# A change to a kernel

A Trainium2 kernel in raw Bass. Each change is traced through the code before it is run; then its result is given, and at the end why.

## The inputs

From the reference program:

~~~python
D_MODEL = 1024
BATCH = 1
SEQ = 256
DEPTH = 1
GRID_W = 64
CTX_LEN = 256
MLA_HEADS = 8
MLA_NOPE = 64
MLA_ROPE = 32
MLA_QK = MLA_NOPE + MLA_ROPE
MLA_V = 64
Q_LORA = 384
KV_LORA = 256
NA_HEADS = 8
NA_DIM = 64
NA_WIN_H = 8
NA_WIN_W = 16
MIX_WIDTH = MLA_HEADS * MLA_V + NA_HEADS * NA_DIM
Q_COLS = Q_LORA + NA_HEADS * NA_DIM
KV_COLS = KV_LORA + MLA_ROPE + 2 * NA_HEADS * NA_DIM
N_GROUPS = 4
EXPERTS_PER_GROUP = 4
N_EXPERTS = N_GROUPS * EXPERTS_PER_GROUP
TOP_K_IN_GROUP = 2
D_EXPERT = 512
Q_BLOCK = 128
ROPE_THETA = 10000.0
NORM_EPS = 1e-6
MASK_VALUE = -1e30
CHUNK = 64
D_MIX = D_MODEL
HEAD_DIM = 64
N_HEADS_A = 8
N_HEADS_B = 8
D_A = N_HEADS_A * HEAD_DIM
D_B = N_HEADS_B * HEAD_DIM
SG_BLOCK = 128
D_FF = 2816
CONV_W = 3
EPS = 1e-6
D_IN = 2 * D_A + 3 * D_B + N_HEADS_B
_drawn_inputs = setup_inputs
def setup_inputs(seed=0):
    out = dict(first_inputs(seed))
    for name, value in second_inputs(seed + 1).items():
        if name != "x":
            out[name + "_2"] = value
    return out
def setup_inputs(seed=0):
    import zlib
    import numpy as np
    out = dict(_drawn_inputs(seed))
    spreads = {}
    factors = {'b_mod': 2.728,
     'norm_attn_g': 8.0,
     'norm_ffn_g': 4.956,
     'q_a_norm_g': 8.0,
     'kv_a_norm_g': 8.0,
     'na_rel_bias': 4.467,
     'b_router_group': 8.0,
     'b_router_expert': 8.0,
     'norm_mix_g_2': 3.508,
     'sg_ln_g_2': 7.938,
     'norm_ffn_g_2': 11.191,
     'b_conv_2': 22.955,
     'norm_final_g_2': 21.554,
     'sg_b_2': 3.254}
    for name, (base, spread) in spreads.items():
        noise = np.random.default_rng([zlib.crc32(name.encode()), seed]).standard_normal(out[name].shape)
        drawn = base * np.exp(spread * noise) if base else spread * noise
        out[name] = __import__('jax').numpy.asarray(drawn.astype(out[name].dtype))
    for name, factor in factors.items():
        out[name] = (out[name] * factor).astype(out[name].dtype)
    return out
~~~

## The kernel

This version passes the check below. Parts that the changes do not touch are left out, as marked.

~~~python
from contextlib import ExitStack
import concourse.bass as bass
from concourse import mybir
P = 128
T = 256
D = 1024
KD = D // P
NT = T // P
H = 8
HD = 64
QK = 96
NOPE, ROPE = 64, 32
QL, KVL = 384, 256
GRID_W = 64
NE, NG, EG = 16, 4, 4
FE = 512
# ... lines 17 to 25 left out
SLOTS = 6
SLOT = 4096
CAP = 64
NPAIR = NE // 2
# ... lines 30 to 33 left out
L_MOE = 21
L_IN2 = L_MOE + 3 * NE
# ... lines 36 to 41 left out
def slot_of(n):
    if n < L_MOE:
        return (3, 4, 5, 2,  3, 4, 5, 3, 4, 5, 3,  4, 5, 3, 4, 5, 3, 4, 5,  3, 4)[n]
    if n < L_IN2:
        return (3, 4, 5, 0, 1, 2)[(n - L_MOE) % 6]
    if n < L_UP:
        return (3, 4, 5, 2, 3,  4, 5)[n - L_IN2]
    if n < L_DOWN:
        return 2 + (n - L_UP) % 2
    return (4, 5, 3, 2, 4, 5)[n - L_DOWN]
def last_in_slot(n):
    before = [m for m in range(n) if slot_of(m) == slot_of(n)]
    return before[-1] if before else None
def landed_count(n):
    first = L_IN2 if n >= L_IN2 else 0
    return 16 * sum(1 for m in range(first, n + 1) if slot_of(m) == slot_of(n))
# ... lines 58 to 67 left out
CON, NCON = columns([("upper", 128), ("ones", 128), ("pick", 2), ("pick8", 8), ("pick20", 20), ("ident", 128), ("tri", 128),
                     ("namask", 64), ("same", 128), ("turn", 128), ("rot", 128), ("cos", T), ("sin", T), ("desc", 4),
                     ("iota", 64)])
# ... lines 71 to 85 left out
OUT_BANK = [[0, 1, 2, 0, 1, 2, 0, 1], [6, 7, 0, 1, 2, 3, 6, 0]]
# ... lines 87 to 89 left out
def chunks(prod, loads, narrow):
    out = []
    for n, (kind, i, _e) in enumerate(prod):
        if kind in narrow:
            first, cols = narrow[kind]
            out.append((loads[kind], 0, KD, first + i * cols, cols, n))
        elif kind in loads and i == 0:
# ... lines 97 to 108 left out
def chunks_after(chunk, n):
    return [c + 4 for c in chunks_of(chunk, n) if chunk[c + 4][5] is not None]
def strip_index(c):
    return sum(1 for m in range(c) if CHUNK2[m][5] is not None and PROD2[CHUNK2[m][5]][0] in STRIPS2)
# ... lines 113 to 119 left out
def nope_rows(h):
    return slice(NOPE * (h % 2), NOPE * (h % 2) + NOPE)
# ... lines 122 to 126 left out
def block_pair_kernel(nc, xT_d, ctxT_d, vec_d, row_d, con_d, w_mod, w_in, w_uq, w_ukv, bias_d, w_out,
                      wr_d, w_gate, w_up, w_down, w_in2, wf_d, sgw_d, w_out2, w_up2, w_down2, gfin_d, out_d):
    with ExitStack() as ctx:
        def sb(name, shape):
            return ctx.enter_context(nc.sbuf_tensor(name, shape, F32))
        def sem(name):
            return ctx.enter_context(nc.semaphore(name))
        banks = [ctx.enter_context(nc.psum_tensor(f"banks{i}", [P, 2, 512], F32)) for i in range(4)]
        bank = [banks[i // 2][:, i % 2, :] for i in range(8)]
        with ExitStack() as first:
            def sb_first(name, shape):
                return first.enter_context(nc.sbuf_tensor(name, shape, F32))
            ring = sb_first("ring", [P, SLOTS, SLOT])
# ... lines 140 to 143 left out
        with ExitStack() as early:
            def sb_early(name, shape):
                return early.enter_context(nc.sbuf_tensor(name, shape, F32R))
            sb_early("below_slot_2", [P, 2, SLOT])
            hT_lo = sb_early("hT_lo", [P, KD, 2 * T])
            sb_early("below_big", [P, 3 * SLOT + 2 * KD * T])
            hT_hi = sb_early("hT_hi", [P, KD, 2 * T])
        def sb_r(name, shape):
            return ctx.enter_context(nc.sbuf_tensor(name, shape, F32R))
        w_hi = sb_r("w_hi", [P, 2, 2, 1024])
        w_lo = sb_r("w_lo", [P, 2, 2, 1024])
        sb_r("over_slots_2_to_5", [P, 4, SLOT])
# ... lines 156 to 178 left out
        small = sb("small", [P, 16, 32])
        posm = sb("posm", [P, 2 * NE])
        turns_f = sb("turns_f", [P, 3])
        tiny = sb("tiny", [P, 16])
        turns_i = ctx.enter_context(nc.sbuf_tensor("turns_i", [P, 2], mybir.dt.int32))
# ... lines 184 to 189 left out
        outtok = ring[:, 2, 0:2048].rearrange("p (q n) -> p q n", n=D)
# ... lines 191 to 198 left out
        pick_t = arena[:, 0:2048].rearrange("p (q e s) -> p q e s", q=NT, s=CAP)
        pick_w = arena[:, 2048:2304].rearrange("p (q e s) -> p q e s", q=NT, s=CAP)
        place = arena[:, 4096:6400].rearrange("p (i t) -> p i t", t=T)
        ysb = arena[:, 6400:7424]
        xs = att[:, 0:2, :].rearrange("p a (k s) -> p (a k) s", s=2 * CAP)
        hid = att[:, 2, :]
        hidT = att[:, 3, :].rearrange("p (f s) -> p f s", s=2 * CAP)
# ... lines 206 to 229 left out
        upper = con[:, CON["upper"]:CON["upper"] + P]
        upper_ones = con[:, CON["upper"]:CON["upper"] + 2 * P]
        ones = con[:, CON["ones"]:CON["ones"] + P]
# ... lines 233 to 235 left out
        iota = con[:, CON["iota"]:CON["iota"] + CAP]
# ... lines 237 to 243 left out
        def chunk_src(chunk, c):
            load, k, nk, col, cols, _ = chunk[c]
            width = {L_QL: QL, L_KVL: 288}.get(load, 512)
            w = ring[:, slot_of(load), 0:KD * width].rearrange("p (k n) -> p k n", k=KD)
            return w[:, k:k + nk, col:col + cols]
        def chunk_part(part, chunk, c):
            _, _, nk, _, cols, _ = chunk[c]
            return part[:, (c % 4) // 2, c % 2, 0:nk * cols].rearrange("p (k n) -> p k n", k=nk)
        def granule(part, j, half):
            return part[:, j % 2, half, :].rearrange("p (k n) -> p k n", n=P)
        def up_half_of(j, half):
            w = ring[:, 2 + j // 2, :].rearrange("p (k g n) -> p k g n", k=KD, g=2)
            return w[:, :, half, (j % 2) * P:(j % 2 + 1) * P]
        def down_half_of(d, half):
            at = (2 * (d % 2) + half) * D
            return ring[:, slot_of(L_DOWN + d // 2), at:at + D]
        mix_lo = (hT_lo[:, :, 0:T], hid_hi[:, 0:KD, :])
        mix_hi = (h2_hi, hid_lo[:, 10:10 + KD, :])
        gated = lnt
        def v_(name, i, n=1):
            return vec[:, VEC[name] + i:VEC[name] + i + n]
        landed = [sem(f"landed{i}") for i in range(SLOTS)]
        used = sem("used")
        landed2 = {i: sem(f"landed2_{i}") for i in range(2, SLOTS)}
        mod_streamed, mod_copied, mod_picked = sem("mod_streamed"), sem("mod_copied"), sem("mod_picked")
        mod_first = sem("mod_first")
        in_x, in_ctx, in_vec, in_con, in_row = sem("in_x"), sem("in_ctx"), sem("in_vec"), sem("in_con"), sem("in_row")
        in_sg, in_bias = sem("in_sg"), sem("in_bias")
        silu_c = sem("silu_c")
        vstep, astep = sem("vstep"), sem("astep")
# ... lines 274 to 293 left out
        wr_scaled, tok_sq, tok_inv = sem("wr_scaled"), sem("tok_sq"), sem("tok_inv")
        logits, ediff, eexp = sem("logits"), sem("ediff"), sem("eexp")
        comb_done, counted, turns_ready = sem("comb_done"), sem("counted"), sem("turns_ready")
        tok_t, tok_a = sem("tok_t"), sem("tok_a")
        picked_t, posm_moved = sem("picked_t"), sem("posm_moved")
# ... lines 299 to 305 stand in the diff
        sg_zero, ln_var, ln_std, vn_done, sg_mm, sg_done = (sem("sg_zero"), sem("ln_var"), sem("ln_std"),
                                                            sem("vn_done"), sem("sg_mm"), sem("sg_done"))
        sg_t, sg_a, sg_d = sem("sg_t"), sem("sg_a"), sem("sg_d")
        proj2_out, resid2 = sem("proj2_out"), sem("resid2")
        wide_hi, wide_lo = sem("wide_hi"), sem("wide_lo")
# ... lines 311 to 319 left out
        def through(n):
# ... lines 321 to 332 left out
            if n < L_MOE:
# ... lines 334 to 358 left out
        def _(sp):
            def issue(n, src, cols=SLOT):
                prev = last_in_slot(n)
                if prev is not None and not L_MOE <= prev < L_IN2:
                    sp.wait_ge(*through(prev))
                sp.dma_start(ring[:, slot_of(n), 0:cols], src).then_inc(
                    (landed2 if n >= L_IN2 else landed)[slot_of(n)], 16)
# ... lines 366 to 368 left out
            sp.dma_start(xT[:, :, :], xT_d).then_inc(in_x, 16)
            for n in range(4):
                issue(n, w_mod[n])
            sp.dma_start(ctxT, ctxT_d).then_inc(in_ctx, 16)
            issue(L_QL, *w_in_part("ql"))
            issue(L_KVL, *w_in_part("kvl"))
            sp.dma_start(con[:, CON_FIRST:NCON], con_d[:, CON_FIRST:NCON]).then_inc(in_rest, 16)
            issue(L_NAQ, *w_in_part("naq"))
            sp.dma_start(row[:, :], row_d.broadcast_to([P, NROW])).then_inc(in_row, 16)
            sp.dma_start(wr[:, :, :], wr_d).then_inc(in_row, 16)
            issue(L_NAK, *w_in_part("nak"))
            issue(L_NAV, *w_in_part("nav"))
            issue(L_UQ, w_uq, 3 * 768)
            issue(L_UKV, w_ukv, 2 * 1024)
            for n in range(4, N_MOD):
                issue(L_MOD2 + n - 4, w_mod[n])
# ... lines 385 to 410 stand in the diff
            for e in range(2):
                issue(L_UP + e, w_up2[e])
            with sp.Fori(0, (N_UP - 1) // 2 - 1) as i:
                for e in range(2):
                    sp.wait_ge(wide_lo, i * 8 + (4 * e + 4))
                    sp.dma_start(ring[:, slot_of(L_UP + e), :], w_up2[i * 2 + (2 + e)]
                                 ).then_inc(landed2[slot_of(L_UP + e)], 16)
# ... lines 418 to 421 left out
            for q in range(NT):
                for half in range(2):
                    cols = slice(half * 512, (half + 1) * 512)
                    sp.wait_ge(row_out, 2 * q + half + 1)
                    sp.dma_start(out_d[q * P:(q + 1) * P, cols], outtok[:, q, cols]).then_inc(out_done, 16)
            sp.wait_ge(out_done, 16 * 2 * NT)
        @block.gpsimd
        def _(pool):
            def rope_rows(h):
                return slice(32 * rope_group(h), 32 * rope_group(h) + 32)
            pool.wait_ge(shifted_lo, 2 * KD)
            pool.wait_ge(kr_done, 1)
            for h in range(4):
                nc.gpsimd.tensor_copy(kT[rope_rows(h), h:H:4, :],
                                      kr[rope_rows(h), :].unsqueeze(1).broadcast_to([32, 2, 512]))
# ... lines 437 to 441 left out
            for half in range(2):
# ... lines 443 to 449 left out
                nc.gpsimd.tensor_tensor(b, b, namask.unsqueeze(1).broadcast_to([P, 32, GRID_W]),
# ... lines 451 to 460 left out
            nc.gpsimd.tensor_tensor(nck0[:, :, :], nck[:, :, 0:P], tri.unsqueeze(1).broadcast_to([P, H, P]),
                                    ALU.add).then_inc(nck_done, 1)
            pool.wait_ge(nck_done, 1)
            nc.gpsimd.tensor_tensor(nck[:, :, P:T], nck[:, :, P:T], tri.unsqueeze(1).broadcast_to([P, H, P]),
                                    ALU.add).then_inc(nck_done, 1)
            pool.wait_ge(ATT[1]["scores"], len(UNITS2))
            pool.dma_start(g_row, gfin_d.broadcast_to([P, D])).then_inc(in_gfin, 16)
        @block.scalar
        def _(act):
# ... lines 470 to 488 left out
            def chunk_to_hi(stage, chunk, c):
                load = chunk[c][0]
                if c == 0 or chunk[c - 1][0] != load:
                    act.wait_ge((landed2 if load >= L_IN2 else landed)[slot_of(load)], landed_count(load))
                nc.scalar.activation(chunk_part(w_hi, chunk, c), chunk_src(chunk, c), ACT.Copy
                                     ).then_inc(chunk_hi[stage], 1)
# ... lines 495 to 577 left out
            def exps(units, A, s):
                _, h, q, nk = units[s]
# ... lines 580 to 585 left out
            def turn_copy(units, A, s):
                _, h, q, nk = units[s]
# ... lines 588 to 630 left out
            nc.scalar.activation(small[:, 0:2, 0:20], small[:, 0:2, 0:20], ACT.Exp).then_inc(eexp, 1)
            prefetch(ACT.Silu)
            act.wait_ge(turns_ready, 1)
            windows = act.value_load(turns_i[0:1, 0:1], min_val=1, max_val=T // CAP)
            with act.Fori(0, windows) as w:
                def inputs(p):
                    act.wait_ge(gathered, p)
                    for k in range(4):
# ... lines 639 to 652 stand in the diff
                with act.Fori(0, NPAIR - 1) as i:
# ... lines 654 to 660 stand in the diff
                act.wait_ge(resid_m, k + 1)
                nc.scalar.activation(sq[:, k, :], xT[:, k, :], ACT.Square).then_inc(squared, 1)
            act.wait_ge(var, NORM_STEP[2] + 1)
            nc.scalar.activation(rs[:, 0:4], rs[:, 0:4], ACT.Sqrt).then_inc(std, 1)
            for c in range(2, 4):
# ... lines 666 to 706 left out
            nc.scalar.activation(small[:, 6, 0:16], small[:, 6, 0:16], ACT.Sqrt).then_inc(ln_std, 1)
# ... lines 708 to 710 left out
            link(nc.scalar.activation(small[:, 1, 0:16], small[:, 1, 0:16], ACT.Exp))
            nc.scalar.activation(small[:, 1, 0:16], small[:, 1, 0:16], ACT.Ln, bias=1.0).then_inc(f_ln, 1)
# ... lines 713 to 736 left out
            def down_hi(d, half):
                if d % 2 == 0 and half == 0:
                    act.wait_ge(landed2[slot_of(L_DOWN + d // 2)], landed_count(L_DOWN + d // 2))
# ... lines 740 to 743 left out
            def after_out2(m):
# ... lines 745 to 747 left out
                elif m < 6:
                    if m == 4:
                        act.wait_ge(landed2[slot_of(L_UP)], landed_count(L_UP))
# ... lines 751 to 757 left out
            def pair(i, j, first=False, last=False):
                b = j % 2
                for half in range(2):
# ... lines 761 to 763 left out
                    else:
                        if b == 0 and half == 0:
                            act.wait_ge(landed2[3 - j // 2], i * 16 + landed_count(L_UP + 1 + j // 2))
# ... lines 767 to 799 left out
        def _(pe):
            def slot(n, k):
                return ring[:, slot_of(n), 0:SLOT // k * k].rearrange("p (k n) -> p k n", k=k)
            def arrive(n):
                pe.wait_ge((landed2 if n >= L_IN2 else landed)[slot_of(n)], landed_count(n))
            def mod_stream(n, b, row=0, first=True, final=True):
                arrive(n)
                w = slot(n, KD)
# ... lines 808 to 820 left out
            def square_sum(part):
                pe.wait_ge(squares[0], part + 1)
                at = slice(part * T, (part + 1) * T)
                for k in range(KD):
                    last = nc.tensor.matmul(bank[7][:, at], ones, hT[:, k, at], start=(k == 0), stop=(k == KD - 1))
# ... lines 826 to 839 left out
            def latent_sums():
                pe.wait_ge(lat_sq, 1)
                for k in range(3):
                    last = nc.tensor.matmul(bank[4][:, 0:T], ones, attf[:, k * T:(k + 1) * T],
                                            start=(k == 0), stop=(k == 2))
                last.then_inc(lat_ss, 1)
                for k in range(2):
                    last = nc.tensor.matmul(bank[5][:, :], ones, attf[:, 768 + 512 * k:1280 + 512 * k],
# ... lines 848 to 850 left out
            def tile_product(stage, chunk, c, dst, x_hi, x_lo, hi_done, lo_done, passes=range(3)):
                pe.wait_ge(chunk_hi[stage], c + 1)
                for n in passes:
                    part, x, done = ((w_hi, x_hi, hi_done), (w_lo, x_hi, None), (w_hi, x_lo, lo_done))[n]
                    if part is w_lo:
                        pe.wait_ge(chunk_lo[stage], c + 1)
                    for k in range(KD):
                        if done is not None:
                            pe.wait_ge(done[0], done[1] + k + 1)
                        last = nc.tensor.matmul(dst, chunk_part(part, chunk, c)[:, k, :], x[:, k, :],
                                                start=(part is w_hi and x is x_hi and k == 0),
                                                stop=(x is x_lo and k == KD - 1))
                return last
            def rope_keys(dst, shift):
                pe.wait_ge(normed, NORMED[0] + 2 * KD)
                w = ring[:, slot_of(L_KVL), 0:KD * 288].rearrange("p (k n) -> p k n", k=KD)
# ... lines 867 to 875 left out
            def strip_product(stage, chunk, cs_, dst, x_hi, x_lo, release=None, ks=range(KD)):
                for k in ks:
                    c = cs_[k // 2]
                    if k % 2 == 0:
                        pe.wait_ge(chunk_hi[stage], c + 1)
                        pe.wait_ge(chunk_lo[stage], c + 1)
# ... lines 882 to 887 left out
                    if release is not None and k % 2 == 1 and k < KD - 1:
                        last.then_inc(release, 1)
                return last
            for n, (kind, i, _e) in enumerate(PROD):
# ... lines 892 to 901 left out
                elif kind in ("ql", "kvl", "naq", "nak"):
                    c = chunks_of(CHUNK1, n)[0]
                    cols = T if kind in ("ql", "naq") else 2 * T
                    first = {0: 0, 3: KD}.get(n)
                    last = tile_product(0, CHUNK1, c, dst[:, 0:cols], hT_hi[:, :, 0:cols], hT_lo[:, :, 0:cols],
                                        None if first is None else (shifted, first),
                                        None if first is None else (shifted_lo, first))
# ... lines 909 to 911 left out
                elif kind in ("uq", "ur"):
# ... lines 913 to 915 left out
                    w = ring[:, slot_of(L_UQ), 0:2304].rearrange("p (k n) -> p k n", k=3)
# ... lines 917 to 920 left out
                elif kind == "kn":
                    w = ring[:, slot_of(L_UKV), 0:2048].rearrange("p (k n) -> p k n", k=2)
# ... lines 923 to 925 left out
                elif kind == "vm":
                    w = ring[:, slot_of(L_UKV), 0:2048].rearrange("p (k n) -> p k n", k=2)
# ... lines 928 to 983 left out
            def pair_scores(s):
# ... lines 985 to 987 left out
                for e in range(2):
                    if a == 0:
                        lhs, rhs = qT[:, 2 * hp + e, q * P:(q + 1) * P], kT[:, 2 * hp + e, :]
                    else:
                        rows = slice(HD * e, HD * (e + 1))
# ... lines 993 to 1021 left out
            def out_part(stage, chunk, c, m, ks):
                high, low = chunk_part(w_hi, chunk, c + m), chunk_part(w_lo, chunk, c + m)
                dst = bank[OUT_BANK[stage][m]][:, 0:T]
                for k in ks:
                    nc.tensor.matmul(dst, high[:, k, :], mix_hi[stage][:, k, :], start=(k == 0), stop=False)
                    nc.tensor.matmul(dst, low[:, k, :], mix_hi[stage][:, k, :], start=False, stop=False)
                    last = nc.tensor.matmul(dst, high[:, k, :], mix_lo[stage][:, k, :], start=False, stop=(k == KD - 1))
                return last
            def out_split(stage, c, m):
                pe.wait_ge(chunk_hi[stage], c + m + 1)
                pe.wait_ge(chunk_lo[stage], c + m + 1)
            def out_bank_free(stage, m, freed):
                before = [n for n in range(m) if OUT_BANK[stage][n] == OUT_BANK[stage][m]]
                if before:
                    pe.wait_ge(freed, before[-1] + 1)
# ... lines 1037 to 1044 left out
            def router(k, cols, weights, moving):
                g = 32 * (k % 4)
                return nc.tensor.matmul(bank[3][g:g + 32, cols], weights[:, k, :], moving, start=(k < 4), stop=(k >= 4),
# ... lines 1048 to 1074 left out
            for m in range(KD):
# ... lines 1076 to 1079 left out
                if m == 1:
                    pe.wait_ge(in_row, 32)
                    pe.wait_ge(wr_scaled, 1)
                    for k in range(KD):
                        router(k, slice(T, T + 1), wr, mod[:, 24 + k, 0:1])
                if m >= 2:
                    turn_x(m - 2)
                if m == 5:
                    for k in range(4):
                        router(k, slice(0, T), wr_x, xT[:, k, :])
            turn_x(6)
            for k in range(4, 7):
                router(k, slice(0, T), wr_x, xT[:, k, :])
            pe.wait_ge(resid, KD)
            router(7, slice(0, T), wr_x, xT[:, 7, :]).then_inc(logits_part, 1)
            turn_x(7)
            def norm_sum(r, meanwhile=lambda: None):
# ... lines 1097 to 1108 left out
                for c in order:
                    dst = (bank[6 + (c < NT)][:, (c % NT) * P:(c % NT + 1) * P] if r == 2
                           else sums[:, T + c * P:T + (c + 1) * P])
                    last = nc.tensor.matmul(dst, rs[:, c:c + 1].broadcast_to([P, P]), ident, start=True, stop=True)
# ... lines 1113 to 1116 left out
                nc.tensor.matmul(bank[3][:, 288 + 32 * q:308 + 32 * q], logit_parts[:, q * P:(q + 1) * P], pick20,
                                 start=True, stop=True)
            nc.tensor.matmul(bank[3][:, 352:372], logit_parts[:, T:T + 1].broadcast_to([P, P]), pick20,
                             start=True, stop=True).then_inc(logits, 1)
            zero = cs[:, 0, 47:48].bitcast(mybir.dt.bfloat16)[:, 0:1]
# ... lines 1122 to 1139 stand in the diff
                for m in range(KD):
                    last = nc.tensor.matmul(yacc(m), ysb[:, m * P:(m + 1) * P], place[:, i, :],
                                            start=False, stop=False, skip_group_check=True)
                    if final and m % 2 == 1 and m < KD - 1:
                        last.then_inc(scattered_bank[m // 2], 1)
                last.then_inc(scattered, 1)
            with pe.Fori(0, windows) as w:
                def gather(at):
                    for k in range(KD):
                        for q in range(NT):
                            last = nc.tensor.matmul(bank[k // 4][:, (k % 4) * P:(k % 4 + 1) * P],
                                                    h2tok[:, q, k * P:(k + 1) * P],
                                                    arena[:, bass.ds(at + q * 1024, P)],
# ... lines 1153 to 1172 stand in the diff
                    for f in range(4):
                        last = nc.tensor.transpose(bank[2][:, f * P:(f + 1) * P], hid[:, f * P:(f + 1) * P], ident)
                    last.then_inc(hid_t, 1)
                    pe.wait_ge(picked, w * 8 + i + 1)
                    for q in range(NT):
                        last = nc.tensor.transpose(bank[3][:, q * P:(q + 1) * P],
                                                   pick_w[:, q, :, :], ident)
                    last.then_inc(place_t, 1)
                    if not last_pair:
# ... lines 1182 to 1209 stand in the diff
            def bank2_free(n):
                before = [m for m in range(n) if BANK2[m] == BANK2[n]]
                if before:
                    e, count = copied(PROD2, before[-1])
                    pe.wait_ge(prod2_a if e == "A" else prod2_d, count)
# ... lines 1215 to 1236 left out
            def product2(kind, i, parts=None):
                n = at2(kind, i)
                if parts is None or 0 in parts:
# ... lines 1240 to 1247 left out
                elif kind in STRIPS2:
                    parts = range(4) if parts is None else parts
# ... lines 1250 to 1253 left out
                elif kind in ("q", "k"):
                    parts = range(3) if parts is None else parts
                    done = 2 in parts
                    last = tile_product(1, CHUNK2, chunks_of(CHUNK2, n)[0], dst[:, 0:T], h2_hi, h2_lo, None, None, parts)
                elif kind == "cq":
                    pe.wait_ge(lf_done, 1)
                    nc.tensor.matmul(dst[:, 0:8], upper, lf[:, 0, :], start=True, stop=True)
                    nc.tensor.matmul(dst[:, 8:16], ones, lf[:, 0, :], start=True, stop=False)
                    last = nc.tensor.matmul(dst[:, 8:16], upper, lf[:, 1, :], start=False, stop=True)
                elif kind == "nck":
                    for j in range(2):
                        h = 2 * i + j
                        nc.tensor.matmul(dst[:, j * T:(j + 1) * T], lf[:, 0, h:h + 1].broadcast_to([P, P]),
                                         upper_ones, start=True, stop=False)
                        last = nc.tensor.matmul(dst[:, j * T + P:(j + 1) * T], lf[:, 1, h:h + 1].broadcast_to([P, P]),
                                                upper, start=False, stop=True)
# ... lines 1270 to 1433 left out
        def _(dve):
# ... lines 1435 to 1440 left out
            def bc(ap, axis, shape):
                return ap.unsqueeze(axis).broadcast_to(shape)
            def low_part(dst, src, high):
                return V.tensor_tensor(dst, src, high.bitcast(F32), ALU.subtract)
            def chunk_to_lo(stage, chunk, c):
                dve.wait_ge(chunk_hi[stage], c + 1)
                low_part(chunk_part(w_lo, chunk, c), chunk_src(chunk, c), chunk_part(w_hi, chunk, c)
                         ).then_inc(chunk_lo[stage], 1)
# ... lines 1449 to 1463 left out
            link(V.tensor_tensor(mod[:, 0:16, :], bank[6][:, 0:32].rearrange("p (n c) -> p n c", c=2),
                                 bc(v_("b_mod", 0, 16), 2, [P, 16, 2]), ALU.add))
            link(V.scalar_tensor_tensor(A1[:, :, :], mod[:, 8:16, :], 1.0, bc(v_("g_attn", 0, 8), 2, [P, 8, 2]),
# ... lines 1467 to 1488 left out
            def out_of_psum(n):
# ... lines 1490 to 1496 left out
                elif kind == "kr":
                    link(V.tensor_copy(tiny[:, 14:16], bank[4][:, T:T + 2]))
                    for half in range(2):
                        at = slice(half * T, (half + 1) * T)
# ... lines 1501 to 1523 left out
                elif kind == "rotq":
                    ins = V.tensor_tensor(rtmp, src[:, :].rearrange("p (r t) -> p r t", t=T), bc(sin, 1, [P, 2, T]), ALU.mult)
# ... lines 1526 to 1529 left out
                if kind == "rotq":
                    link(V.tensor_tensor(qr, qr, bc(cos, 1, [P, 2, T]), ALU.mult))
                    dve.wait_ge(prod_d, copied(PROD, n)[1])
                    for h in range(4):
                        rows = slice(32 * rope_group(h), 32 * rope_group(h) + 32)
# ... lines 1535 to 1594 left out
            def maxes(units, A, s):
                _, h, q, nk = units[s]
# ... lines 1597 to 1605 left out
            def scale(units, A, s):
                _, h, q, nk = units[s]
# ... lines 1608 to 1624 left out
                        scale(units, A, s - 1)
                    beside(s)
                    if s >= 7 and s % 4 == 3:
                        outputs(units, A, (s - 7) // 4)
            cq = small[:, 3, 0:16]
# ... lines 1630 to 1635 stand in the diff
                                       ALU.mult, ALU.add).then_inc(resid, 1)
                if m < 4:
                    chunk_to_lo(0, CHUNK1, OUT1 + 4 + m)
            def norm(r, gain, dst):
                dve.wait_ge(sumsq, SUMMED[r] + 1)
# ... lines 1641 to 1651 left out
            small_rows = [small[:, n:n + 2, 0:20] for n in range(0, 14, 2)]
# ... lines 1653 to 1657 left out
            def over_row(t):
                return t.unsqueeze(3).broadcast_to([P, NT, 5, 4])
# ... lines 1660 to 1668 left out
            def top(of, n, onehot):
                link(V.tensor_reduce(per_row(best, n), rows(of), AX, ALU.max))
                link(V.tensor_tensor(rows(marks), rows(of), over_row(per_row(best, n)), ALU.is_equal))
                link(V.tensor_tensor(rows(marks), rows(marks),
                                     desc.unsqueeze(1).unsqueeze(1).broadcast_to([P, NT, 5, 4]), ALU.mult))
                link(V.tensor_reduce(per_row(best, n + 5), rows(marks), AX, ALU.max))
                link(V.tensor_tensor(rows(onehot), rows(marks), over_row(per_row(best, n + 5)), ALU.is_equal))
# ... lines 1676 to 1679 left out
            chosen = small[:, 14, :].rearrange("p (q g e) -> p q g e", q=NT, g=NG)
            V.tensor_tensor(chosen, rows(both_)[:, :, 1:5, :], ones1[:, :, 0:4].unsqueeze(3).broadcast_to([P, NT, NG, EG]),
                            ALU.mult).then_inc(comb_done, 1)
            V.tensor_tensor(rows(added), rows(values), over_row(per_row(best)), ALU.subtract).then_inc(ediff, 1)
            dve.wait_ge(counted, 1)
            top_n, windows_f = turns_f[:, 0:1], turns_f[:, 1:2]
            link(V.tensor_reduce(top_n, bank[3][:, 416:432], AX, ALU.max))
            link(V.tensor_scalar(windows_f, top_n, float(CAP), 1.0, ALU.is_gt, ALU.add))
            for c in range(2, T // CAP):
                link(V.scalar_tensor_tensor(windows_f, top_n, float(c * CAP), windows_f, ALU.is_gt, ALU.add))
# ... lines 1690 to 1695 stand in the diff
            link(V.tensor_reduce(group_sum, added[:, :, 0:4], AX, ALU.add))
            link(V.tensor_tensor(flat, small[:, 14, :].rearrange("p (q n) -> p q n", q=NT), added[:, :, 4:20], ALU.mult))
            link(V.tensor_reduce(weight_sum, flat, AX, ALU.add))
            link(V.tensor_tensor(weight_sum, weight_sum, group_sum, ALU.mult))
            link(V.reciprocal(weight_sum, weight_sum))
            link(V.tensor_tensor(flat, flat, bc(weight_sum, 2, [P, NT, NE]), ALU.mult))
# ... lines 1702 to 1718 stand in the diff
                    for k in range(4, KD):
# ... lines 1720 to 1743 stand in the diff
            chunk_to_lo(1, CHUNK2, 0)
            for m in range(KD):
                if m == KD - 2:
                    dve.wait_ge(scattered, windows * 9 + 1)
                elif m % 2 == 0:
                    dve.wait_ge(scattered_bank[m // 2], windows)
# ... lines 1750 to 1774 left out
            f2, fa, lfr = small[:, 0, 0:16], small[:, 1, 0:16], small[:, 2, 0:16]
            def forget():
                n = at2("f", 0)
                dve.wait_ge(prod2_ready, n + 1)
                V.tensor_tensor(f2.rearrange("p (q h) -> p q h", q=NT),
                                bank[BANK2[n]][:, 0:16].rearrange("p (q h) -> p q h", q=NT),
                                bc(row[:, ROW["f_bias"]:ROW["f_bias"] + 8], 1, [P, NT, 8]), ALU.add
# ... lines 1782 to 1790 left out
            def layer_norm():
                dve.wait_ge(prod2_a, 2)
                mu, vr = small[:, 5, 0:16], small[:, 6, 0:16]
# ... lines 1794 to 1797 left out
                link(V.tensor_tensor(v3, v3, bc(mu, 2, [P, 16, HD]), ALU.subtract))
# ... lines 1799 to 1801 left out
            def layer_norm_end():
                vr = small[:, 6, 0:16]
# ... lines 1804 to 1806 left out
                link(V.tensor_tensor(v3, v3, bc(vr, 2, [P, 16, HD]), ALU.mult))
                V.tensor_tensor(vg[:, :, :], vg[:, :, :], bc(row[:, ROW["sg_ln"]:ROW["sg_ln"] + 512], 1, [P, NT, 512]),
# ... lines 1809 to 1818 left out
            for b in range(2):
                dve.wait_ge(sg_mm, b + 1)
                at = slice(4 * b * HD, 4 * (b + 1) * HD)
                def by_head(t):
                    return t[:, :, at].rearrange("p q (h d) -> p h q d", d=HD)
                link(V.tensor_tensor(by_head(gated), bank[SG_BANK[b]][:, :].rearrange("p (h q d) -> p h q d", q=NT, d=HD),
                                     v_("sg_b", 4 * b, 4).unsqueeze(2).unsqueeze(3).broadcast_to([P, 4, NT, HD]), ALU.add))
# ... lines 1826 to 1906 left out
            for q in range(NT):
# ... lines 1908 to 1913 left out
                for half in range(2):
                    cols = slice(half * 512, (half + 1) * 512)
                    V.scalar_tensor_tensor(outtok[:, q, cols], ytok(q, half)[:, :], rs[:, 4 + q:5 + q], g_row[:, cols],
                                           ALU.mult, ALU.mult).then_inc(row_out, 1)
def kernel(**inputs):
# ... lines 1919 to 1923 left out
    def tiles(v):
        return v.reshape(-1, P).T
    def featuremajor(x):
        return _np.ascontiguousarray(x.T.reshape(KD, P, T).transpose(1, 0, 2))
    vec = _np.concatenate([
        _np.stack([tiles(a["c"][0]), tiles(a["c_ctx"])], axis=2).reshape(P, 16), tiles(a["b_mod"][0]),
        tiles(a["norm_attn_g"][0]), tiles(a["norm_ffn_g"][0]), tiles(a["q_a_norm_g"][0]), tiles(a["kv_a_norm_g"][0]),
        tiles(a["final_norm_g"]), tiles(a["norm_mix_g_2"][0]), tiles(a["norm_ffn_g_2"][0]), tiles(a["b_conv_2"][0]),
        tiles(a["w_conv_2"][0].reshape(-1)), a["sg_b_2"][0].T], axis=1)
    row = _np.concatenate([a["b_router_group"][0], a["b_router_expert"][0], a["f_bias_2"][0],
                           a["sg_ln_g_2"][0].reshape(-1)])[None]
    wr = _np.concatenate([a["w_router_group"][0], a["w_router_expert"][0]], axis=1).reshape(KD, P, 20)
# ... lines 1936 to 1940 left out
    con[:, CON["upper"]:CON["upper"] + P] = i <= j
    con[:, CON["ones"]:CON["ones"] + P] = 1.0
# ... lines 1943 to 1949 left out
    half = ROPE // 2
# ... lines 1951 to 1957 left out
    con[:, CON["iota"]:CON["iota"] + CAP] = 1 + _np.arange(CAP)
# ... lines 1959 to 1963 left out
    dr = k[None] // GRID_W - q[:, None] // GRID_W + 7
    dc = _np.clip(k[None] % GRID_W - q[:, None] % GRID_W + 15, 0, 30)
    bias = a["na_rel_bias"][0][:, dr, dc].reshape(H, NT, P, T).transpose(2, 0, 1, 3).reshape(P, -1)
    def by_columns(w, width=512):
# ... lines 1968 to 1974 stand in the diff
    w_in = _np.concatenate([by_rows(w_in[:, at:at + width]) for at, width in
                            ((0, QL), (896, 288), (384, 512), (1184, 512), (1696, 512))], axis=1)
    w_up2 = a["w_up_2"][0].reshape(KD, P, 2, N_UP, 2 * P).transpose(3, 1, 0, 2, 4).reshape(N_UP, P, SLOT)
    def columns_of(w, heads, first, n):
        return [w[:, h * (w.shape[1] // H) + first:h * (w.shape[1] // H) + first + n] for h in heads]
# ... lines 1980 to 1983 left out
    feeds = {
# ... lines 1985 to 1987 left out
        "w_gate": by_expert(a["w_gate"][0]), "w_up": by_expert(a["w_up"][0]), "w_down": by_expert(a["w_down"][0]),
        "w_in2": by_columns(a["w_in_2"][0][:, 0:2560]), "wf": _np.concatenate([a["w_in_2"][0][:, 2560:], _np.zeros((D, 24), _np.float32)],
                                                           axis=1).reshape(KD, P, 32).transpose(1, 0, 2),
# ... lines 1991 to 1995 left out
    for name, v in feeds.items():
        v = _np.ascontiguousarray(v)
        arrays[f"in_{name}"] = v
        args.append(nc.dram_tensor(f"in_{name}", v.shape, _mybir.dt.from_np(v.dtype), kind="ExternalInput").ap())
# ... lines 2000 to 2002 left out
~~~

## The check

Each version is built for the chip and then run in the instruction-level simulator with its race detector on. The run must end, and the outputs must be finite and agree with the reference within bounds. A version can fail by a data race, a semaphore race, a deadlock, NaN or inf, wrong values, a read of memory that it has not written, or a refusal by the build. The simulator fills memory that was never written with NaN and refuses most reads of bytes that still belong to an earlier tile. The race detector takes semaphore waits and drains, with what follows from them, as order. Queue order serves between TensorE's matmuls and transposes, except in the row-tile case below; on another engine it does not order a compute instruction's write after an earlier compute instruction's read, whatever the distance. It also counts as data races, when nothing orders them, two engines on one PSUM bank and 32-partition quadrant, reads included; two matmuls from different row tiles of one tiling mode into one bank and quadrant; and two Pool instructions in which different Q7 cores both read or both write the same 16 partitions, the cores being counted from each operand's start partition. A wait on an engine's compute instruction covers its earlier compute instructions. Most reads of SBUF or PSUM bytes last written under another tensor's name are refused, padding included.

## Change 1, to the kernel above

~~~diff
--- before.py
+++ after.py
@@ -299,7 +299,7 @@
         picked, place_t, place_done = sem("picked"), sem("place_t"), sem("place_done")
         gathered, xs_a, xs_d = sem("gathered"), sem("xs_a"), sem("xs_d")
         silu_g, hid_made, hid_t, hidT_done = sem("silu_g"), sem("hid_made"), sem("hid_t"), sem("hidT_done")
-        y_half, y_a, y_d, scattered = sem("y_half"), sem("y_a"), sem("y_d"), sem("scattered")
+        y_a, y_d, scattered = sem("y_a"), sem("y_d"), sem("scattered")
         scattered_bank, resid_m = [sem(f"scattered_bank{i}") for i in range(3)], sem("resid_m")
         prod2_ready, prod2_a, prod2_d = sem("prod2_ready"), sem("prod2_a"), sem("prod2_d")
         f_abs, f_ln, lf_done, nck_done = sem("f_abs"), sem("f_ln"), sem("lf_done"), sem("nck_done")
@@ -385,26 +385,28 @@
             for n in range(2):
                 issue(L_OUT + n, w_out[n])
             def expert_loads(i, before=None):
-                for j in range(6):
-                    n = L_MOE + j
-                    if before is None:
+                for j in range(12):
+                    stage, half, e = j // 4, j // 2 % 2, j % 2
+                    n = L_MOE + 2 * stage + e
+                    if before is not None:
+                        sp.wait_ge(used, before + (j + 1))
+                    elif half == 0:
                         sp.wait_ge(*((proj_out, KD) if slot_of(n) < 3 else through(last_in_slot(n))))
-                    else:
-                        sp.wait_ge(used, before + (j + 1))
-                    src = (w_gate, w_up, w_down)[j // 2][i * 2 + j % 2]
-                    sp.dma_start(ring[:, slot_of(n), :], src).then_inc(landed[slot_of(n)], 16)
+                    cols = slice(half * SLOT // 2, (half + 1) * SLOT // 2)
+                    sp.dma_start(ring[:, slot_of(n), cols], (w_gate, w_up, w_down)[stage][i * 2 + e][:, cols]
+                                 ).then_inc(landed[slot_of(n)], 16)
             expert_loads(0)
             with sp.Fori(0, NPAIR - 1) as i:
-                expert_loads(i + 1, i * 6)
+                expert_loads(i + 1, i * 12)
             sp.wait_ge(turns_ready, 1)
             more = sp.value_load(turns_i[0:1, 1:2], min_val=0, max_val=T // CAP - 1)
             with sp.If(more > 0):
                 with sp.Fori(0, more) as w:
                     with sp.Fori(0, NPAIR) as i:
-                        expert_loads(i, w * 48 + i * 6 + 42)
+                        expert_loads(i, w * 96 + i * 12 + 84)
             for n in range(5):
                 if n < 4:
-                    sp.wait_ge(used, more * 48 + (43, 44, 45, 48)[n])
+                    sp.wait_ge(used, more * 96 + (87, 88, 91, 96)[n])
                 issue(L_IN2 + n, w_in2[(1, 0, 2, 3, 4)[n]])
             for n in range(2):
                 issue(L_OUT2 + n, w_out2[n])
@@ -639,14 +641,14 @@
                         nc.scalar.activation(xs[:, k, :], bank[0][:, k * P:(k + 1) * P], ACT.Identity,
                                              bias=mod[:, 24 + k, 0:1], scale=A2[:, k:k + 1]).then_inc(xs_a, 1)
                 def pair(i, last=False):
-                    act.wait_ge(used, w * 48 + i * 6 + 2)
+                    act.wait_ge(used, w * 96 + i * 12 + 4)
                     nc.scalar.activation(hid, bank[2][:, :], ACT.Silu).then_inc(silu_g, 1)
                     act.wait_ge(place_t, w * 8 + i + 1)
                     nc.scalar.activation(arena[:, bass.ds(i * T + (4096 + T), T)], bank[3][:, 0:T], ACT.Identity
                                          ).then_inc(place_done, 1)
                     if not last:
                         inputs(w * 16 + i * 2 + 3)
-                    act.wait_ge(y_half, w * 8 + i + 1)
+                    act.wait_ge(used, w * 96 + i * 12 + 10)
                     act.wait_ge(scattered, w * 9 + i + 2)
                     nc.scalar.activation(ysb[:, 0:512], bank[2][:, :], ACT.Identity).then_inc(y_a, 1)
                 inputs(w * 16 + 1)
@@ -654,7 +656,7 @@
                     pair(i)
                 pair(NPAIR - 1, last=True)
             prefetch(ACT.Sqrt)
-            act.wait_ge(used, windows * 48)
+            act.wait_ge(used, windows * 96)
             for c in range(2):
                 chunk_to_hi(1, CHUNK2, c)
             for k in range(KD):
@@ -1122,18 +1124,25 @@
             def clear(b):
                 return nc.tensor.matmul(bank[b][:, :], zero.broadcast_to([P, P]), zero.broadcast_to([P, 512]),
                                         start=True, stop=False, skip_group_check=True)
+            def stay_awake(n):
+                for _ in range(n):
+                    clear(2)
+            def ones_and_zeros(t):
+                return t.bitcast(mybir.dt.bfloat16).rearrange("p (n two) -> p n two", two=2)[:, :, 1]
+            stay_awake(16)
+            pe.wait_ge(comb_done, 1)
+            first_q, second_q = (ones_and_zeros(small[:, 14, NE * q:NE * (q + 1)]) for q in range(NT))
+            upper_b, ones_b = ones_and_zeros(upper), ones_and_zeros(ones)
+            nc.tensor.matmul(bank[3][:, 384:400], upper_b, first_q, start=True, stop=True)
+            nc.tensor.matmul(bank[3][:, 400:416], ones_b, first_q, start=True, stop=False)
+            nc.tensor.matmul(bank[3][:, 400:416], upper_b, second_q, start=False, stop=True)
+            nc.tensor.matmul(bank[3][:, 416:432], ones_b, first_q, start=True, stop=False)
+            nc.tensor.matmul(bank[3][:, 416:432], ones_b, second_q, start=False, stop=True).then_inc(counted, 1)
             for b in range(4):
                 pe.wait_ge(tok_a, (1, 2, 3, 4)[b])
                 last = clear(4 + b)
             last.then_inc(scattered, 1)
-            pe.wait_ge(comb_done, 1)
-            chosen = small[:, 14, :].rearrange("p (q e) -> p q e", q=NT)
-            nc.tensor.matmul(bank[3][:, 384:400], upper, chosen[:, 0, :], start=True, stop=True)
-            nc.tensor.matmul(bank[3][:, 400:416], ones, chosen[:, 0, :], start=True, stop=False)
-            nc.tensor.matmul(bank[3][:, 400:416], upper, chosen[:, 1, :], start=False, stop=True)
-            for q in range(NT):
-                last = nc.tensor.matmul(bank[3][:, 416:432], ones, chosen[:, q, :], start=(q == 0), stop=(q == 1))
-            last.then_inc(counted, 1)
+            stay_awake(3)
             pe.wait_ge(turns_ready, 1)
             windows = pe.value_load(turns_i[0:1, 0:1], min_val=1, max_val=T // CAP)
             def scatter(i, final=False):
@@ -1153,20 +1162,22 @@
                                                     start=(q == 0), stop=(q == NT - 1))
                         if k % 4 == 3:
                             last.then_inc(gathered, 1)
+                def arrived(n, half, i):
+                    pe.wait_ge(landed[slot_of(n)], w * 256 + i * 32 + (landed_count(n) + 16 * half))
                 def pair(i, last_pair=False):
                     pe.wait_ge(xs_a, w * 32 + i * 4 + 4)
                     pe.wait_ge(xs_d, w * 32 + i * 4 + 4)
                     for j in range(2):
                         n = L_MOE + 2 * j
-                        for e in range(2):
-                            pe.wait_ge(landed[slot_of(n + e)], w * 128 + i * 16 + landed_count(n + e))
-                        pe.wait_ge((y_a, y_d)[j], w * 9 + i + 1)
+                        pe.wait_ge((y_a, y_d)[j], w * 8 + i + 1)
                         for k in range(KD):
                             for e in range(2):
+                                if k % 4 == 0:
+                                    arrived(n + e, k // 4, i)
                                 last = nc.tensor.matmul(bank[2 + j][CAP * e:CAP * (e + 1), :],
                                                         xs[:, k, CAP * e:CAP * (e + 1)], slot(n + e, KD)[:, k, :],
                                                         start=(k == 0), stop=(k == KD - 1))
-                                if k == KD - 1:
+                                if k % 4 == 3:
                                     last.then_inc(used, 1)
                     scatter(i)
                     pe.wait_ge(hid_made, w * 8 + i + 1)
@@ -1182,28 +1193,26 @@
                         pe.wait_ge(picked_t, w * 3 + 3)
                         gather(i * P + P)
                     pe.wait_ge(hidT_done, w * 8 + i + 1)
-                    for e in range(2):
-                        pe.wait_ge(landed[slot_of(L_MOE + 4 + e)], w * 128 + i * 16 + landed_count(L_MOE + 4 + e))
                     for half in range(2):
                         if half == 1:
                             pe.wait_ge(place_done, w * 8 + i + 1)
+                        for e in range(2):
+                            arrived(L_MOE + 4 + e, half, i)
                         for f in range(4):
                             for e in range(2):
                                 last = nc.tensor.matmul(bank[2 + half][CAP * e:CAP * (e + 1), :],
                                                         hidT[:, f, CAP * e:CAP * (e + 1)],
-                                                        slot(L_MOE + 4 + e, 4)[:, f, half * 512:(half + 1) * 512],
+                                                        slot(L_MOE + 4 + e, KD)[:, 4 * half + f, :],
                                                         start=(f == 0), stop=(f == 3))
-                                if half == 1 and f == 3:
+                                if f == 3:
                                     last.then_inc(used, 1)
-                        if half == 0:
-                            last.then_inc(y_half, 1)
                 pe.wait_ge(picked_t, w * 3 + 1)
                 gather(0)
                 with pe.Fori(0, NPAIR - 1) as i:
                     pair(i)
                 pair(NPAIR - 1, last_pair=True)
-                pe.wait_ge(y_a, w * 9 + 9)
-                pe.wait_ge(y_d, w * 9 + 9)
+                pe.wait_ge(y_a, w * 8 + 9)
+                pe.wait_ge(y_d, w * 8 + 9)
                 scatter(NPAIR, final=True)
             norm_sum(2)
             lf = small[:, 2, 0:16].rearrange("p (q h) -> p q h", q=NT)
@@ -1630,6 +1639,8 @@
             dve.wait_ge(in_row, 32)
             V.tensor_tensor(wr_x, wr[:, :, :], bc(A2[:, :], 2, [P, KD, 32]), ALU.mult).then_inc(wr_scaled, 1)
             V.memset(place[:, 0, :], 0.0)
+            V.memset(ysb[:, 0:512], 0.0).then_inc(y_a, 1)
+            V.memset(ysb[:, 512:1024], 0.0).then_inc(y_d, 1)
             for m in range(KD):
                 dve.wait_ge(proj_out, m + 1)
                 V.scalar_tensor_tensor(xT[:, m, :], bank[OUT_BANK[0][m]][:, 0:T], mod[:, 16 + m, 0:1], xT[:, m, :],
@@ -1690,6 +1701,11 @@
             link(V.tensor_scalar(turns_f[:, 2:3], windows_f, -1.0, None, ALU.add))
             V.tensor_copy(turns_i[:, :], turns_f[:, 1:3]).then_inc(turns_ready, 1)
             link(V.tensor_tensor(posm[:, :], bank[3][:, 384:416], small[:, 14, :], ALU.mult))
+            slots = posm[:, :].rearrange("p (q e) -> p q e", q=NT)
+            def pick_first():
+                V.tensor_tensor(pick_t[:, :, 0:2, :], iota.unsqueeze(1).unsqueeze(1).broadcast_to([P, NT, 2, CAP]),
+                                bc(slots[:, :, 0:2], 3, [P, NT, 2, CAP]), ALU.is_equal).then_inc(picked_t, 1)
+            pick_first()
             weight_sum, group_sum = rs[:, 0:2], rs[:, 2:4]
             flat = small[:, 15, :].rearrange("p (q n) -> p q n", q=NT)
             dve.wait_ge(eexp, 1)
@@ -1702,17 +1718,6 @@
             dve.wait_ge(turns_ready, 1)
             windows = dve.value_load(turns_i[0:1, 0:1], min_val=1, max_val=T // CAP)
             with dve.Fori(0, windows) as w:
-                dve.wait_ge(scattered, w * 9 + 1)
-                slots = posm[:, :].rearrange("p (q e) -> p q e", q=NT)
-                V.tensor_tensor(pick_t[:, :, 0:2, :], iota.unsqueeze(1).unsqueeze(1).broadcast_to([P, NT, 2, CAP]),
-                                bc(slots[:, :, 0:2], 3, [P, NT, 2, CAP]), ALU.is_equal).then_inc(picked_t, 1)
-                for q in range(NT):
-                    V.tensor_tensor(pick_t[:, q, 2:NE], bc(iota, 1, [P, NE - 2, CAP]),
-                                    bc(slots[:, q, 2:NE], 2, [P, NE - 2, CAP]), ALU.is_equal).then_inc(picked_t, 1)
-                V.memset(ysb[:, 0:512], 0.0).then_inc(y_a, 1)
-                V.memset(ysb[:, 512:1024], 0.0).then_inc(y_d, 1)
-                dve.wait_ge(picked_t, w * 3 + 3)
-                V.tensor_scalar(posm[:, :], posm[:, :], -float(CAP), None, ALU.add).then_inc(posm_moved, 1)
                 weights = small[:, :, :].rearrange("p a b -> p (a b)")
                 def inputs(p):
                     dve.wait_ge(gathered, p)
@@ -1720,24 +1725,31 @@
                         V.tensor_scalar(xs[:, k, :], bank[1][:, (k - 4) * P:(k - 3) * P], A2[:, k:k + 1],
                                         mod[:, 24 + k, 0:1], ALU.mult, ALU.add).then_inc(xs_d, 1)
                 def pair(i, last=False):
-                    dve.wait_ge(posm_moved, w + 1)
                     for q in range(NT):
                         ins = V.tensor_tensor(pick_w[:, q],
                                               arena[:, bass.ds(i * P + 1024 * q, P)].rearrange("p (e s) -> p e s", e=2),
                                               bc(weights[:, bass.ds(i * 2 + (15 * 32 + NE * q), 2)], 2, [P, 2, CAP]),
                                               ALU.mult)
                     ins.then_inc(picked, 1)
+                    if last:
+                        dve.wait_ge(posm_moved, w + 1)
+                        pick_first()
                     dve.wait_ge(silu_g, w * 8 + i + 1)
-                    dve.wait_ge(used, w * 48 + i * 6 + 4)
+                    dve.wait_ge(used, w * 96 + i * 12 + 8)
                     V.tensor_tensor(hid, hid, bank[3][:, :], ALU.mult).then_inc(hid_made, 1)
                     dve.wait_ge(hid_t, w * 8 + i + 1)
                     V.tensor_copy(hidT[:, :, :].rearrange("p f s -> p (f s)"), bank[2][:, :]).then_inc(hidT_done, 1)
                     if not last:
                         inputs(w * 16 + i * 2 + 4)
-                    dve.wait_ge(used, w * 48 + i * 6 + 6)
+                    dve.wait_ge(used, w * 96 + i * 12 + 12)
                     dve.wait_ge(scattered, w * 9 + i + 2)
                     V.tensor_copy(ysb[:, 512:1024], bank[3][:, :]).then_inc(y_d, 1)
                 inputs(w * 16 + 2)
+                for q in range(NT):
+                    V.tensor_tensor(pick_t[:, q, 2:NE], bc(iota, 1, [P, NE - 2, CAP]),
+                                    bc(slots[:, q, 2:NE], 2, [P, NE - 2, CAP]), ALU.is_equal).then_inc(picked_t, 1)
+                dve.wait_ge(picked_t, w * 3 + 3)
+                V.tensor_scalar(posm[:, :], posm[:, :], -float(CAP), None, ALU.add).then_inc(posm_moved, 1)
                 with dve.Fori(0, NPAIR - 1) as i:
                     pair(i)
                 pair(NPAIR - 1, last=True)
@@ -1968,7 +1980,7 @@
         k, n = w.shape[0] // P, w.shape[1] // width
         return w.reshape(k, P, n, width).transpose(2, 1, 0, 3).reshape(n, P, k * width)
     def by_expert(w):
-        return w.reshape(NE, -1, P, w.shape[2]).transpose(0, 2, 1, 3).reshape(NE, P, SLOT)
+        return w.reshape(NE, -1, P, w.shape[2] // FE, FE).transpose(0, 2, 3, 1, 4).reshape(NE, P, SLOT)
     def by_rows(w):
         return w.reshape(-1, P, w.shape[1]).transpose(1, 0, 2).reshape(P, -1)
     w_in = a["w_in"][0]
~~~

### Trace

1. Hunks in order.
- Semaphores: `y_half` is removed.
- SP: each expert load becomes two half-slot DMAs on `landed[slot]`; `used` counts go 6→12 per pair and 48→96 per window.
- ACT: waits on `used` renumbered, `y_half` replaced by `used ... + 10`.
- PE setup: `stay_awake` into bank 2, the counting matmuls moved ahead of the clears of banks 4 to 7 and read as bf16.
- PE pair: `arrived` per half, `used` per half, down weights indexed `4 * half + f`.
- DVE: `ysb` memsets moved early, `pick_first` added before the window loop and in the last pair, the other picks moved after `inputs`.
- Host: `by_expert` layout.

2. Host layout. For w_gate, `w.shape[2] // FE` is 1, so each partition holds [8 k][512]; columns 0:2048 are k 0 to 3, which is `half` 0. For w_down it is 2, giving [2 halves][4 f][512], and `slot(n, KD)[:, 4 * half + f, :]` picks the right 512 columns. Values are right once landed.

3. `used` numbering. Gate: k=3 gives 1 (e0), 2 (e1); k=7 gives 3, 4. Up gives 5 to 8; down half 0 gives 9, 10; half 1 gives 11, 12. ACT waits 4 before Silu and 10 before reading bank 2; DVE waits 8 and 12. All agree. Reload j waits `before + (j + 1)`, exactly the increment of the half that it overwrites. The window tail waits 87, 88, 91, 96 for slots 3, 4, 5, 2: gate e0 last use 84+3, gate e1 84+4, up e0 84+7, down e1 84+12. Those agree, so overwriting a half still being read is closed.

4. `landed` numbering. Slots for L_MOE..+5 are 3, 4, 5, 0, 1, 2. Let B be the increments on landed[3] before the experts; `landed_count(L_MOE)` is B+16. PE waits B+16 for half 0 of pair 0, B+32 for half 1, B+48 for half 0 of pair 1 (`i * 32`). The arithmetic fits 32 per pair.

5. Are those counts met only by the intended DMA? In `expert_loads(0)`, j=0 writes slot 3 columns 0:2048 and increments landed[3] by 16; j=2 writes columns 2048:4096 and increments the same landed[3]. For `before is None`, only `elif half == 0` waits. Between j=0 and j=2 SP does not wait for the first DMA's landing. Both DMAs are in flight on landed[3] together.
PE then does `pe.wait_ge(landed[3], B+16)` at k=0 and reads half 0. The DMA page of the Trainium skill states that a DMA's engines each post a +1 as they finish, that DMAs from one issuing engine do not complete in FIFO order, and that two in-flight DMAs sharing a semaphore let a wait for the first be filled by the second's early completions. So B+16 can be reached by, say, 10 increments of j=0 and 6 of j=2, with half 0 incomplete. Nothing in the printed lines separates them.

6. Does the steady state repeat it? For pair 1, j=0 is issued after `used` ≥ 1, which PE raises at k=3 of pair 0. At that time pair 0's half 1 for slot 3 may still be landing: PE waits for it only at k=4, `B+32`. Half 0 of pair 1 adds to the same semaphore, so the wait for B+32 has two possible sources again. A middle pair does the same with `i * 32` added, and slots 4, 5, 0, 1, 2 behave alike. Is there a barrier in the old form? It issued one DMA per slot and reissued only after `used`, which followed PE's wait for that very landing, so only one DMA per semaphore was outstanding. The change removes that property. Visible `in_row` waits, where two DMAs share a semaphore, ask for the full 32, which is unambiguous.

7. Bank 2 in `stay_awake`. OUT_BANK[0] uses bank 2 for m=2 and m=5; `pe.wait_ge(resid, KD)` precedes. The banks that `turn_x` writes stand in left-out lines, though the clears gated by `tok_a` point at banks 4 to 7. The later `stay_awake(3)` precedes the first gate matmul, which has start=True at k=0. No fault is visible.

8. Counting in bf16. The high half of fp32 1.0 is 0x3F80, bf16 1.0, at index 1; `upper`, `ones` and `chosen` hold 0 or 1. `comb_done` is waited before the reads. Sums in PSUM stay fp32 and at most 256, so they are exact. Columns 384:432 of bank 3 are opened by `start=True` at each group's first matmul and closed by `stop=True` at its last, one group after another.

9. `ysb`. DVE raises `y_a` and `y_d` once; the first PE wait `w * 8 + i + 1` = 1 is met by that, and ACT's first `y_a` comes after `scattered` ≥ 2, hence after PE passed it. In window 1, ysb keeps window 0's last values, but `place[:, 0]` stays zero since `place_done` writes begin at 4096+T, so scatter(0) adds zeros. Counts w*8+9 agree with one write per pair plus one.

10. `pick_first`. `picked_t` is 1, then 3 per window with the last pair's call; PE waits w*3+1 and w*3+3. The last pair's write to experts 0 and 1 follows `posm_moved`, and the gather that read them finished before `inputs(w * 16 + 2)`. Whether arena 0:2048 is free at the early call depends on left-out lines.

11. Weighing. Step 5 holds for the first pair and for every slot: a half's wait can be met by another half's increments, and no printed line orders the two DMAs. The stale weight read that follows is a data consequence; the ambiguous wait is the root and is met at pair 0. The forecast is a report of a semaphore race on a `landed` semaphore, with the main doubt being whether the detector treats same-queue DMAs as ordered.

Verdict before the run: it fails with a semaphore race (chance of passing: 13 in 100).

### Result

The version failed with a semaphore race.

~~~text
SemaphoreRace: PE (I-2887) waits for semaphore $103 landed3 >= 128, which can be met by SP (I-96) (incremented it to 128) and also by SP (I-99) (incremented it to 144): on hardware the wait may pass after either.
~~~

## Why change 1 failed

Another version passed the same check. Against the failing version:

~~~diff
--- before.py
+++ after.py
@@ -263,6 +263,7 @@
         def v_(name, i, n=1):
             return vec[:, VEC[name] + i:VEC[name] + i + n]
         landed = [sem(f"landed{i}") for i in range(SLOTS)]
+        landed_later = [sem(f"landed_later{i}") for i in range(SLOTS)]
         used = sem("used")
         landed2 = {i: sem(f"landed2_{i}") for i in range(2, SLOTS)}
         mod_streamed, mod_copied, mod_picked = sem("mod_streamed"), sem("mod_copied"), sem("mod_picked")
@@ -394,7 +395,7 @@
                         sp.wait_ge(*((proj_out, KD) if slot_of(n) < 3 else through(last_in_slot(n))))
                     cols = slice(half * SLOT // 2, (half + 1) * SLOT // 2)
                     sp.dma_start(ring[:, slot_of(n), cols], (w_gate, w_up, w_down)[stage][i * 2 + e][:, cols]
-                                 ).then_inc(landed[slot_of(n)], 16)
+                                 ).then_inc((landed, landed_later)[half][slot_of(n)], 16)
             expert_loads(0)
             with sp.Fori(0, NPAIR - 1) as i:
                 expert_loads(i + 1, i * 12)
@@ -1163,7 +1164,10 @@
                         if k % 4 == 3:
                             last.then_inc(gathered, 1)
                 def arrived(n, half, i):
-                    pe.wait_ge(landed[slot_of(n)], w * 256 + i * 32 + (landed_count(n) + 16 * half))
+                    if half == 0:
+                        pe.wait_ge(landed[slot_of(n)], w * 128 + i * 16 + landed_count(n))
+                    else:
+                        pe.wait_ge(landed_later[slot_of(n)], w * 128 + i * 16 + 16)
                 def pair(i, last_pair=False):
                     pe.wait_ge(xs_a, w * 32 + i * 4 + 4)
                     pe.wait_ge(xs_d, w * 32 + i * 4 + 4)
~~~

In `expert_loads`, the two half-slot DMAs of one weight matrix both end in `.then_inc(landed[slot_of(n)], 16)`. For the first pair only half 0 waits, so SP issues both halves with no wait for the first to land.

Slot 3 takes seven loads before the experts, which leaves `landed3` at 112. Half 0 raises it to 128 and half 1 to 144. In `arrived`, PE waits for `landed_count(n) + 16 * half` = 128 for half 0, which is the threshold in the message; increments of the second DMA can supply part of it.

The deciding rule is on the Trainium skill's DMA page: a DMA posts up to 16 separate increments, DMAs from one issuer do not complete in FIFO order, and in-flight DMAs sharing a semaphore make a wait for the first unsafe. The message applies that rule. A chip could be harmed, since the page records stale reads from this pattern in one test program.

The kernel before the change issued one DMA per slot and reloaded only after `used`, which followed PE's wait for that landing.

The repair adds `landed_later`, sends half 1 to it, and has `arrived` wait on it. Each semaphore then has one DMA in flight, because the matching `used` value comes after PE's wait for that half. That cures the fault.

The trace in hindsight. Step 5 decided it: two DMAs in flight on `landed[3]`, with B+16 reachable through increments of either. Recounted, B is 112, so B+16 is 128 and B+32 is 144, the values in the message. Step 6's reading that later pairs repeat the ambiguity follows from the printed waits; the message shows only the first threshold. The result settles step 11's doubt: the checker does not treat the increments of two DMAs on SP's queue as ordered. Steps 7 and 10 rested partly on left-out lines; the version that passed keeps `stay_awake` and `pick_first` unchanged.

To carry over. When one load is split into two DMAs so that a consumer can start on the first part, check that each part in flight has its own semaphore: a lower threshold on a shared one does not identify which DMA landed.
